# Branch projections of the gate phase: split float32r products for two of the three branches, with parts kept in aliased buffers

A Trainium2 kernel in raw Bass, reviewed for correctness before it was run.

## The reference

~~~python
import jax
import jax.numpy as jnp
from jax import lax
import numpy as np
D_MODEL = 1024
BATCH = 1
SEQ = 512
DEPTH = 1
DEC_BATCH = 8
DEC_SEQ = 4
PAST_LEN = 4096
PAGE_SIZE = 128
N_MEM = 256
EPS = 1e-6
ML_HEADS = 4
ML_DH = D_MODEL // 8
ML_W = ML_HEADS * ML_DH
ML_CONV = 4
ML_CHUNK = 64
RW_DH = 64
RW_HEADS = (D_MODEL // 2) // RW_DH
RW_W = RW_HEADS * RW_DH
RW_LORA_W = 64
RW_LORA_A = 64
RW_LORA_G = 128
RW_IN = 3 * RW_W + RW_LORA_W + RW_LORA_A + RW_LORA_G
RW_GN_EPS = 64e-5
XA_HEADS = 4
XA_DH = D_MODEL // 8
XA_W = XA_HEADS * XA_DH
N_BRANCH = 3
BR_W = D_MODEL // 2
IN_W = 2 * ML_W + ML_W + ML_W + 2 * ML_HEADS + RW_IN + XA_W + N_BRANCH * D_MODEL
PK_HEADS = 8
PK_NKEYS = 128
PK_N_EXP = PK_NKEYS * PK_NKEYS
PK_DKEY = 256
PK_TOPK = 16
PK_BLOCK = 128
kernel_name = 'hybrid_mlstm_rwkv7_memattn_peer_step'
def rmsnorm(x, g):
    x32 = x.astype(jnp.float32)
    y = x32 * lax.rsqrt(jnp.mean(x32 * x32, axis=-1, keepdims=True) + EPS)
    return y * g.astype(jnp.float32)
def head_layernorm(x, eps):
    x32 = x.astype(jnp.float32)
    mu = jnp.mean(x32, axis=-1, keepdims=True)
    xc = x32 - mu
    return xc * lax.rsqrt(jnp.mean(xc * xc, axis=-1, keepdims=True) + eps)
def heads(a, n):
    return a.reshape(a.shape[:-1] + (n, a.shape[-1] // n))
def split_points(sizes):
    pts, acc = [], 0
    for s in sizes[:-1]:
        acc += s
        pts.append(acc)
    return pts
def causal_conv(u, buf, w, b):
    T = u.shape[1]
    full = jnp.concatenate([buf.astype(u.dtype), u], axis=1)
    y = b + sum(full[:, j:j + T] * w[j] for j in range(ML_CONV))
    return y, full[:, T:]
def token_shift(u, prev, mu):
    shifted = jnp.concatenate([prev.astype(u.dtype)[:, None, :], u[:, :-1, :]], axis=1)
    return u + (shifted - u) * mu, u[:, -1, :]
def mlstm_chunkwise(q, k, v, i_pre, f_pre, C0, n0, m0):
    B, T, H, Dh = q.shape
    L = ML_CHUNK if T % ML_CHUNK == 0 else T
    nc = T // L
    def to_chunks(a):
        a = a.astype(jnp.float32).reshape((B, nc, L) + a.shape[2:])
        return jnp.moveaxis(jnp.moveaxis(a, 3, 2), 1, 0)
    xs = (to_chunks(q) * (Dh ** -0.5), to_chunks(k), to_chunks(v), to_chunks(i_pre),
          to_chunks(jax.nn.log_sigmoid(f_pre.astype(jnp.float32))))
    causal = jnp.tril(jnp.ones((L, L), dtype=bool))
    def step(carry, inp):
        C, n, m = carry
        qb, kb, vb, ib, lfb = inp
        cumf = jnp.cumsum(lfb, axis=-1)
        logw = jnp.where(causal, cumf[..., :, None] - cumf[..., None, :] + ib[..., None, :], -jnp.inf)
        b_inter = cumf + m[..., None]
        m_t = jnp.maximum(b_inter, jnp.max(logw, axis=-1))
        s = jnp.einsum('bhtd,bhsd->bhts', qb, kb) * jnp.exp(logw - m_t[..., None])
        inter = jnp.exp(b_inter - m_t)
        num = jnp.einsum('bhts,bhsd->bhtd', s, vb) + inter[..., None] * jnp.einsum('bhvk,bhtk->bhtv', C, qb)
        den = jnp.sum(s, axis=-1) + inter * jnp.einsum('bhk,bhtk->bht', n, qb)
        h = num / jnp.maximum(jnp.abs(den), jnp.exp(-m_t))[..., None]
        total = cumf[..., -1]
        logw_end = total[..., None] - cumf + ib
        m_new = jnp.maximum(total + m, jnp.max(logw_end, axis=-1))
        w_end = jnp.exp(logw_end - m_new[..., None])
        decay = jnp.exp(total + m - m_new)
        C_new = decay[..., None, None] * C + jnp.einsum('bhs,bhsv,bhsk->bhvk', w_end, vb, kb)
        n_new = decay[..., None] * n + jnp.einsum('bhs,bhsk->bhk', w_end, kb)
        return (C_new, n_new, m_new), h
    init = (C0.astype(jnp.float32), n0.astype(jnp.float32), m0.astype(jnp.float32))
    (C, n, m), hs = lax.scan(step, init, xs)
    h = jnp.transpose(hs, (1, 0, 3, 2, 4)).reshape(B, T, H, Dh)
    return h, C, n, m
def rwkv7_scan(r, w, k, v, a, b, S0):
    xs = tuple(jnp.moveaxis(t.astype(jnp.float32), 1, 0) for t in (r, w, k, v, a, b))
    def step(S, inp):
        rt, wt, kt, vt, at, bt = inp
        sa = jnp.einsum('bhvk,bhk->bhv', S, at)
        S = S * wt[:, :, None, :] + sa[..., None] * bt[:, :, None, :] + vt[..., None] * kt[:, :, None, :]
        return S, jnp.einsum('bhvk,bhk->bhv', S, rt)
    S, ys = lax.scan(step, S0.astype(jnp.float32), xs)
    return jnp.moveaxis(ys, 0, 1), S
def rwkv7_branch(u, shift0, S0, mu, w0, w2, a0, a2, g2, kk_w, ka_w, rk_w, ln_w, ln_b):
    B, T, _ = u.shape
    us, shift_new = token_shift(u, shift0, mu)
    r, k, v, wl, al, gl = jnp.split(us, split_points([RW_W, RW_W, RW_W, RW_LORA_W, RW_LORA_A, RW_LORA_G]), axis=-1)
    w_log = -jax.nn.softplus(-(w0 + jnp.tanh(wl) @ w2)) - 0.5
    decay = jnp.exp(-jnp.exp(w_log.astype(jnp.float32)))
    a = jax.nn.sigmoid(a0 + al @ a2)
    g = jax.nn.sigmoid(gl) @ g2
    kk = heads(k * kk_w, RW_HEADS).astype(jnp.float32)
    kk = kk * lax.rsqrt(jnp.maximum(jnp.sum(kk * kk, axis=-1, keepdims=True), 1e-24))
    k = k * (1.0 + (a - 1.0) * ka_w)
    rh, kh, vh, ah = heads(r, RW_HEADS), heads(k, RW_HEADS), heads(v, RW_HEADS), heads(a, RW_HEADS)
    y, S_new = rwkv7_scan(rh, heads(decay, RW_HEADS), kh, vh, -kk, kk * ah, S0)
    y = head_layernorm(y, RW_GN_EPS).reshape(B, T, RW_W) * ln_w + ln_b
    bonus = jnp.sum(rh * kh * rk_w, axis=-1, keepdims=True) * vh
    y = (y + bonus.reshape(B, T, RW_W)) * g
    return y, S_new, shift_new
def memory_kv(mem, g, w_k, w_v):
    m = rmsnorm(mem, g)
    return heads(m @ w_k, XA_HEADS), heads(m @ w_v, XA_HEADS)
def memory_attention(q, k, v):
    s = jnp.einsum('bthd,bshd->bhts', q.astype(jnp.float32), k.astype(jnp.float32)) * (XA_DH ** -0.5)
    p = jax.nn.softmax(s, axis=-1)
    return jnp.einsum('bhts,bshd->bthd', p, v.astype(jnp.float32))
def peer(x, w_q, sub_k1, sub_k2, u_tab, v_tab):
    shape = x.shape
    xt = x.reshape(-1, shape[-1])
    n_tok = xt.shape[0]
    n_blk = -(-n_tok // PK_BLOCK)
    xt = jnp.pad(xt, ((0, n_blk * PK_BLOCK - n_tok), (0, 0))).reshape(n_blk, PK_BLOCK, shape[-1])
    def block(xb):
        q = (xb @ w_q).reshape(PK_BLOCK, PK_HEADS, 2, PK_DKEY // 2).astype(jnp.float32)
        s1 = jnp.einsum('thd,kd->thk', q[:, :, 0], sub_k1.astype(jnp.float32))
        s2 = jnp.einsum('thd,kd->thk', q[:, :, 1], sub_k2.astype(jnp.float32))
        v1, i1 = lax.top_k(s1, PK_TOPK)
        v2, i2 = lax.top_k(s2, PK_TOPK)
        cand = (v1[..., :, None] + v2[..., None, :]).reshape(PK_BLOCK, PK_HEADS, PK_TOPK * PK_TOPK)
        cidx = (i1[..., :, None] * PK_NKEYS + i2[..., None, :]).reshape(PK_BLOCK, PK_HEADS, PK_TOPK * PK_TOPK)
        top, pos = lax.top_k(cand, PK_TOPK)
        eidx = jnp.take_along_axis(cidx, pos, axis=-1)
        gate = jax.nn.softmax(top, axis=-1)
        act = jax.nn.gelu(jnp.einsum('thkd,td->thk', u_tab[eidx], xb), approximate=False)
        return jnp.einsum('thk,thkd->td', gate * act, v_tab[eidx])
    out = lax.map(block, xt)
    return out.reshape(n_blk * PK_BLOCK, shape[-1])[:n_tok].reshape(shape)
def trunk_layer(x, mem_k, mem_v, C0, n0, m0, conv0, S0, shift0, lw):
    (norm_mix, w_in, ml_conv_w, ml_conv_b, ml_gate_b, ml_norm_w,
     rw_mu, rw_w0, rw_w2, rw_a0, rw_a2, rw_g2, rw_kk, rw_ka, rw_rk, rw_ln_w, rw_ln_b,
     w_branch, w_out, norm_ffn, pk_wq, pk_k1, pk_k2, pk_u, pk_v) = lw
    B, T, _ = x.shape
    h = rmsnorm(x, norm_mix)
    proj = h @ w_in
    qk_pre, ml_v, ml_o, ml_if, rw_pre, xa_q, gate_pre = jnp.split(
        proj, split_points([2 * ML_W, ML_W, ML_W, 2 * ML_HEADS, RW_IN, XA_W, N_BRANCH * D_MODEL]), axis=-1)
    qk, conv_new = causal_conv(qk_pre, conv0, ml_conv_w, ml_conv_b)
    ml_q, ml_k = jnp.split(jax.nn.silu(qk), 2, axis=-1)
    ml_if = ml_if + ml_gate_b
    h_ml, C_new, n_new, m_new = mlstm_chunkwise(
        heads(ml_q, ML_HEADS), heads(ml_k, ML_HEADS), heads(ml_v, ML_HEADS),
        ml_if[..., :ML_HEADS], ml_if[..., ML_HEADS:], C0, n0, m0)
    h_ml = jax.nn.sigmoid(ml_o) * (head_layernorm(h_ml, EPS).reshape(B, T, ML_W) * ml_norm_w)
    y_rw, S_new, shift_new = rwkv7_branch(rw_pre, shift0, S0, rw_mu, rw_w0, rw_w2, rw_a0, rw_a2, rw_g2,
                                          rw_kk, rw_ka, rw_rk, rw_ln_w, rw_ln_b)
    y_xa = memory_attention(heads(xa_q, XA_HEADS), mem_k, mem_v).reshape(B, T, XA_W)
    branches = jnp.stack([h_ml, y_rw, y_xa], axis=2)
    bproj = jnp.einsum('btnc,ncd->btnd', branches, w_branch)
    gates = jax.nn.sigmoid(gate_pre.reshape(B, T, N_BRANCH, D_MODEL))
    x = x + jnp.sum(gates * bproj, axis=2) @ w_out
    x = x + peer(rmsnorm(x, norm_ffn), pk_wq, pk_k1, pk_k2, pk_u, pk_v)
    return x, (C_new, n_new, m_new, conv_new, S_new, shift_new)
def setup_inputs(seed: int = 0) -> dict:
    key = jax.random.key(seed)
    ks = iter(jax.random.split(key, 48))
    f32 = jnp.float32
    def nrm(shape, scale):
        return jax.random.normal(next(ks), shape, f32) * scale
    def unif(shape, lo, hi):
        return jax.random.uniform(next(ks), shape, f32, lo, hi)
    L = DEPTH
    return {
        'x_prompt': nrm((BATCH, SEQ, D_MODEL), 1.0),
        'x_sample': nrm((DEC_BATCH, DEC_SEQ, D_MODEL), 1.0),
        'state_mlstm_C': nrm((L, DEC_BATCH, ML_HEADS, ML_DH, ML_DH), 0.3),
        'state_mlstm_n': nrm((L, DEC_BATCH, ML_HEADS, ML_DH), 0.3),
        'state_mlstm_m': nrm((L, DEC_BATCH, ML_HEADS), 1.0),
        'state_mlstm_conv': nrm((L, DEC_BATCH, ML_CONV - 1, 2 * ML_W), 1.0),
        'state_rwkv_S': nrm((L, DEC_BATCH, RW_HEADS, RW_DH, RW_DH), 0.3),
        'state_rwkv_shift': nrm((L, DEC_BATCH, RW_IN), 1.0),
        'cache_mem_k': nrm((L, DEC_BATCH, N_MEM, XA_HEADS, XA_DH), 1.0),
        'cache_mem_v': nrm((L, DEC_BATCH, N_MEM, XA_HEADS, XA_DH), 1.0),
        'mem_prompt': nrm((BATCH, N_MEM, D_MODEL), 1.0),
        'norm_mix': 1.0 + nrm((L, D_MODEL), 0.02),
        'w_in': nrm((L, D_MODEL, IN_W), D_MODEL ** -0.5),
        'ml_conv_w': nrm((L, ML_CONV, 2 * ML_W), 0.5),
        'ml_conv_b': nrm((L, 2 * ML_W), 0.02),
        'ml_gate_b': nrm((L, 2 * ML_HEADS), 0.3) + jnp.repeat(jnp.array([0.0, 3.0], f32), ML_HEADS),
        'ml_norm_w': 1.0 + nrm((L, ML_W), 0.02),
        'rw_mu': unif((L, RW_IN), 0.0, 1.0),
        'rw_w0': -1.5 + nrm((L, RW_W), 0.5),
        'rw_w2': nrm((L, RW_LORA_W, RW_W), 0.1),
        'rw_a0': nrm((L, RW_W), 0.1),
        'rw_a2': nrm((L, RW_LORA_A, RW_W), 0.1),
        'rw_g2': nrm((L, RW_LORA_G, RW_W), RW_LORA_G ** -0.5),
        'rw_kk': 1.0 + nrm((L, RW_W), 0.1),
        'rw_ka': 1.0 + nrm((L, RW_W), 0.1),
        'rw_rk': nrm((L, RW_HEADS, RW_DH), 0.1),
        'rw_ln_w': 1.0 + nrm((L, RW_W), 0.02),
        'rw_ln_b': nrm((L, RW_W), 0.02),
        'mem_norm': 1.0 + nrm((L, D_MODEL), 0.02),
        'w_mk': nrm((L, D_MODEL, XA_W), D_MODEL ** -0.5),
        'w_mv': nrm((L, D_MODEL, XA_W), D_MODEL ** -0.5),
        'w_branch': nrm((L, N_BRANCH, BR_W, D_MODEL), BR_W ** -0.5),
        'w_out': nrm((L, D_MODEL, D_MODEL), D_MODEL ** -0.5),
        'norm_ffn': 1.0 + nrm((L, D_MODEL), 0.02),
        'pk_wq': nrm((L, D_MODEL, PK_HEADS * PK_DKEY), D_MODEL ** -0.5),
        'pk_k1': nrm((L, PK_NKEYS, PK_DKEY // 2), (PK_DKEY // 2) ** -0.5),
        'pk_k2': nrm((L, PK_NKEYS, PK_DKEY // 2), (PK_DKEY // 2) ** -0.5),
        'pk_u': nrm((L, PK_N_EXP, D_MODEL), D_MODEL ** -0.5),
        'pk_v': nrm((L, PK_N_EXP, D_MODEL), 0.3),
        'norm_final': 1.0 + nrm((D_MODEL,), 0.02),
    }
def reference(x_prompt, x_sample, state_mlstm_C, state_mlstm_n, state_mlstm_m, state_mlstm_conv,
              state_rwkv_S, state_rwkv_shift, cache_mem_k, cache_mem_v, mem_prompt,
              norm_mix, w_in, ml_conv_w, ml_conv_b, ml_gate_b, ml_norm_w,
              rw_mu, rw_w0, rw_w2, rw_a0, rw_a2, rw_g2, rw_kk, rw_ka, rw_rk, rw_ln_w, rw_ln_b,
              mem_norm, w_mk, w_mv, w_branch, w_out, norm_ffn, pk_wq, pk_k1, pk_k2, pk_u, pk_v,
              norm_final):
    f32 = jnp.float32
    bp = x_prompt.shape[0]
    xp, xs = x_prompt, x_sample
    p_st, s_st = [], []
    for l in range(DEPTH):
        lw = (norm_mix[l], w_in[l], ml_conv_w[l], ml_conv_b[l], ml_gate_b[l], ml_norm_w[l],
              rw_mu[l], rw_w0[l], rw_w2[l], rw_a0[l], rw_a2[l], rw_g2[l], rw_kk[l], rw_ka[l], rw_rk[l],
              rw_ln_w[l], rw_ln_b[l], w_branch[l], w_out[l], norm_ffn[l],
              pk_wq[l], pk_k1[l], pk_k2[l], pk_u[l], pk_v[l])
        mk, mv = memory_kv(mem_prompt, mem_norm[l], w_mk[l], w_mv[l])
        xp, stp = trunk_layer(
            xp, mk, mv,
            jnp.zeros((bp, ML_HEADS, ML_DH, ML_DH), f32), jnp.zeros((bp, ML_HEADS, ML_DH), f32),
            jnp.zeros((bp, ML_HEADS), f32), jnp.zeros((bp, ML_CONV - 1, 2 * ML_W), f32),
            jnp.zeros((bp, RW_HEADS, RW_DH, RW_DH), f32), jnp.zeros((bp, RW_IN), f32), lw)
        p_st.append(stp + (mk, mv))
        xs, sts = trunk_layer(xs, cache_mem_k[l], cache_mem_v[l], state_mlstm_C[l], state_mlstm_n[l],
                              state_mlstm_m[l], state_mlstm_conv[l], state_rwkv_S[l], state_rwkv_shift[l], lw)
        s_st.append(sts)
    y_prompt = rmsnorm(xp, norm_final)
    y_sample = rmsnorm(xs, norm_final)
    def stk(sts, i):
        return jnp.stack([st[i] for st in sts])
    return (y_prompt, y_sample,
            stk(p_st, 0), stk(p_st, 1), stk(p_st, 2), stk(p_st, 3), stk(p_st, 4), stk(p_st, 5),
            stk(p_st, 6), stk(p_st, 7),
            stk(s_st, 0), stk(s_st, 1), stk(s_st, 2), stk(s_st, 3), stk(s_st, 4), stk(s_st, 5))
_drawn_inputs = setup_inputs
def setup_inputs(seed=0):
    import zlib
    import numpy as np
    out = dict(_drawn_inputs(seed))
    spreads = {}
    factors = {'ml_norm_w': 59.792,
     'rw_ln_w': 65.322,
     'rw_ln_b': 61.772,
     'mem_norm': 7.563,
     'norm_final': 20.092,
     'norm_ffn': 19.442,
     'cache_mem_k': 7.963,
     'cache_mem_v': 6.123,
     'rw_rk': 5.668}
    for name, (base, spread) in spreads.items():
        noise = np.random.default_rng([zlib.crc32(name.encode()), seed]).standard_normal(out[name].shape)
        drawn = base * np.exp(spread * noise) if base else spread * noise
        out[name] = jnp.asarray(drawn.astype(out[name].dtype))
    for name, factor in factors.items():
        out[name] = (out[name] * factor).astype(out[name].dtype)
    return out
~~~

## The kernel before

This version passed the check below.

Parts that the change does not touch are left out, as marked.

~~~python
from contextlib import ExitStack
import concourse.bass as bass
from concourse import mybir
F32 = mybir.dt.float32
F32R = mybir.dt.float32r
U32 = mybir.dt.uint32
I32 = mybir.dt.int32
ALU = mybir.AluOpType
ACT = mybir.ActivationFunctionType
AX_X = mybir.AxisListType.X
P = 128
D = 1024
DT = D // P
TP = 512
NB, NS = 8, 4
TS = NB * NS
T = TP + TS
NTT = TP // P + 1
MH = 4
RH, RD = 8, 64
RP = RH // 2
CH = 64
NC = TP // CH
NMEM = 256
NRW = 14
PH, PK, NK = 8, 16, 128
RSEQ = [12, 0, 4, 8, 1, 5, 9, 2, 6, 10, 3, 7, 11, 13]
EPS = 1e-6
GN_EPS = 64e-5
SCALE = float(P) ** -0.5
DECAY = -float.fromhex("0x1.368b2fc6f9609p-1")
LOW = -3.0e38
COLS = [(0, TP), (TP, TS)]
OFF_QK, OFF_V, OFF_O, OFF_IF, OFF_RW = 0, 1024, 1536, 2048, 2056
OFF_XQ = OFF_RW + NRW * P
OFF_GATE = OFF_XQ + 512
NW = 6
NSLOT = 4
VEC = {}
# ... lines 40 to 45 left out
NVEC = _at
RUNS = [(0, 1, 16), (1, 1, 8), (2, 2, 5), (4, 4, 3), (8, 8, 1)]
NCAND = sum(n * w for _, n, w in RUNS)
NGT = 128
ND = T - NGT
EB = 32
NEB = ND // EB
EQT = 4
NQT = NK // EQT
NOH = 4
NRING = 3
NAX = 4
NGR = 6
NGU = 3
TILES = {"M": (0, 10, 1), "P": (10, 11, 2), "R": (21, 7, 1), "N": (28, 8, 2), "G": (36, 58, 2), "Q": (94, 26, 2),
         "E": (120, 8, 2)}
E_FROM = 6
assert sum(n for _, n, _ in TILES.values()) == NK
PTILES = [(ND, NGT)] + [(c, min(P, ND - c)) for c in range(0, ND, P)]
NPT = len(PTILES)
LANDED = {0: 7, 1: 7, 2: 7, 3: 7, 6: 8, 7: 8, 4: 9, 5: 10}
# ... lines 67 to 70 left out
ACC_FROM = 16
HALF = T // 2
NCBLK = 2088
AFTER_YQ = 20800
MEMKV = 25088
AREN = 28400
AREN2 = 19200
def product_order():
# ... lines 79 to 87 left out
    for p in range(RP):
        nxt = [f"r{n}" for n in RSEQ[4 + 3 * p:7 + 3 * p]] + 2 * [""]
        o += [x for x in (f"w{p}", f"a{p}", nxt[0], f"kn{p}", nxt[1], f"bn{p}", nxt[2]) if x]
    inv = lambda i, j: [f"i{2 * i}_{j}", f"i{2 * i + 1}_{j}"]
    o += ["ab0", "nt0", "ab1", "nt1"]
    for j in range(1, 11):
        o += inv(0, j)
    for i in range(NC // 2):
        c, d, more = 2 * i, 2 * i + 1, i + 1 < NC // 2
        nxt = (lambda j: inv(i + 1, j)) if more else (lambda j: [])
        o += [f"ab{c + 2}", f"nt{c + 2}"] if more else []
        o += [f"tr{c}", f"u{c}"]
# ... lines 100 to 111 left out
    for n in range(DT):
        for j in range(3):
            o += [f"gb{n}_{j}", f"gg{n}_{j}"]
    o += [f"x{n}" for n in range(DT)]
    o += ["ms2", "pq0", "xt"]
# ... lines 117 to 119 left out
ORDER = product_order()
NO = {k: i for i, k in enumerate(ORDER)}
NPROD = len(ORDER)
def product_slots():
    slots, turns, n = {}, {}, [0] * NSLOT
    for i, k in enumerate(ORDER):
        slots[k], turns[k] = i % NSLOT, n[i % NSLOT]
        n[i % NSLOT] += 1
    return slots, turns, n
SLOT, TURN, MADE = product_slots()
def weight_stream():
    s = [("if", "w_in", 0, DT, OFF_IF, 8, "gf")]
    s += [(f"qk{n}", "w_in", 0, DT, OFF_QK + n * P, P, f"qk{n}") for n in range(8)]
    s += [(f"v{c}", "w_in", 0, DT, OFF_V + c * P, P, f"v{NTT - 1}") for c in range(4)]
    s += [(f"o{h}", "w_in", 0, DT, OFF_O + h * P, P, f"o{h}") for h in range(MH)]
    s += [(f"r{n}", "w_in", 0, DT, OFF_RW + n * P, P, f"r{n}") for n in RSEQ]
    s += [(f"mk{h}", "w_mk", 0, DT, h * P, P, f"mk{h}") for h in range(MH)]
    s += [(f"mv{c}", "w_mv", 0, DT, c * P, P, "mv1") for c in range(4)]
    s += [(f"xq{h}", "w_in", 0, DT, OFF_XQ + h * P, P, f"xq{h}") for h in range(MH)]
    for n in range(DT):
        for j in range(3):
            s += [(f"gb{n}_{j}", "w_branch", 4 * j, 4, n * P, P, f"gb{n}_{j}")]
            s += [(f"gg{n}_{j}", "w_in", 0, DT, OFF_GATE + j * D + n * P, P, f"gg{n}_{j}")]
    s += [(f"x{n}", "w_out", 0, DT, n * P, P, f"x{n}") for n in range(DT)]
    s += [(f"pq{i}", "wq", 0, DT, i * P, P, f"pq{i}") for i in range(16)]
    return s
WS = weight_stream()
WNO = {w[0]: i for i, w in enumerate(WS)}
SPLIT = [f"gg{n}_{j}" for n in range(DT) for j in range(3)] + [f"x{n}" for n in range(DT)]
def tile_chunk(i):
    first, n, _ = TILES["E"]
    if i >= first:
        return E_FROM + i - first
    return i if i < E_FROM else i + n
def tile_stores(phase, i):
    first, n, _ = TILES[phase]
    return 64 * ((first + n + 1 - i) // 2)
def part_slot(t, part):
    return 10 + 10 * t + part
def hots_slot(u):
    return part_slot(1, 0) + 24 + u * 75 // (8 * NEB)
def units_slot(u):
    return hots_slot(u) + 2
def copy_slot(u):
    return hots_slot(u) + 3
def units_at(slot_of, s):
    return [u for u in range(8 * NEB) if slot_of(u) == s]
def dotted_by(s):
    first, even, early = part_slot(0, 9) + 5, part_slot(NPT - 1, 9) + 3, 26
    if s < even:
        return max(0, s - first) * early // (even - first)
    return min(P, early + (s - even) * (P - early) // (NK - 2 - even))
def dot_slot(j):
    return min(s for s in range(NK) if dotted_by(s + 1) > j)
def gathered_by(e):
    return min(P, max(0, (e - ACC_FROM) * P // (NK - 2 - ACC_FROM)))
def bc(ap, axis, n):
    a = ap.unsqueeze(axis)
    shape = list(a.shape)
    shape[axis] = n
    return a.to_broadcast(shape)
class Steps:
    def __init__(self, eng, own):
        self.eng, self.own, self.n = eng, own, {}
    def __call__(self, ins, sem=None):
        sem = self.own if sem is None else sem
        k = id(sem)
        self.n[k] = self.n.get(k, 0) + 1
        ins.then_inc(sem, 1)
        self.eng.wait_ge(sem, self.n[k])
def hybrid_layer(nc, a, o):
    ctx = ExitStack()
    with ctx:
        def sb(name, shape, dt=F32, stack=ctx):
            return stack.enter_context(nc.sbuf_tensor(name, shape, dt))
        sems = {}
        def S(name):
            if name not in sems:
                sems[name] = ctx.enter_context(nc.semaphore(name))
            return sems[name]
        XT = sb("XT", [P, DT, T])
        vec = sb("vec", [P, NVEC])
        ident = sb("ident", [P, P])
        ones = sb("ones", [P, P])
        iota = sb("iota", [P, P])
        rstd = sb("rstd", [P, T])
        warm = sb("warm", [P, 1])
        early = ExitStack()
        CBLK = sb("CBLK", [P, NCBLK], stack=early)
        HT = sb("HT", [P, DT, T], stack=early)
        W = sb("W", [P, NW, DT, P], stack=early)
        BR = sb("BR", [P, 12, T], stack=early)
        part = ExitStack()
        arena = sb("arena", [P, AREN], stack=part)
        part.close()
        SGB = sb("SGB", [P, 3, T], stack=part)
        TMP = sb("TMP", [P, 2, T], stack=part)
        YM = sb("YM", [P, 2, T], stack=part)
        DH, DL, YH, YL = [sb(n, [P, DT, T], F32R, part) for n in ("DH", "DL", "YH", "YL")]
        GWH, GWL = [sb(n, [P, 2, DT, P], F32R, part) for n in ("GWH", "GWL")]
        part.close()
        early.close()
        AX = sb("AX", [P, NAX, ND])
        IT = sb("IT", [P, 3, ND])
        WGT, GATG, ACTG = [sb(n, [P, P]) for n in ("WGT", "GATG", "ACTG")]
        EIDX = sb("EIDX", [P, 2, P], U32)
        GU = [sb(f"GU{i}", [P, D]) for i in range(NGU - 1)]
        spare = NCBLK + DT * T - NAX * ND - 3 * ND - 5 * P - (NGU - 1) * D
        assert spare >= 0
        sb("spare", [P, spare])
        HI, LO_ = [sb(n, [P, NRING, DT * P], F32R) for n in ("HI", "LO")]
        XH, XL = [sb(n, [P, DT, ND], F32R, part) for n in ("XH", "XL")]
        OH = sb("OH", [P, NOH, 2, 4, P], stack=part)
        part.close()
        sb("XHL", [P, 2 * DT * ND], stack=part)
        TQ = sb("TQ", [P, 4, D], stack=part)
        part.close()
        GROW = sb("GROW", [P, NGR, D], stack=part)
        ACC = sb("ACC", [P, 2, D], stack=part)
        part.close()
        YO = sb("YO", [P, DT, T], stack=part)
        part.close()
        sb("XHLOH", [P, 2 * DT * ND + NOH * 8 * P])
        RAW = sb("RAW", [P, NRING, DT * P])
        XTOK = sb("XTOK", [P, D])
        GU.append(sb(f"GU{NGU - 1}", [P, D]))
        arena2 = sb("arena2", [P, AREN2], stack=part)
        part.close()
        GST = sb("GST", [P, 2, P, EB])
        GQ = sb("GQ", [P, 2, NEB, EQT, EB])
        AIN = sb("AIN", [P, NAX, ND])
        WH, WL = [sb(n, [P, NRING, ND], F32R) for n in ("WH", "WL")]
        PS = ctx.enter_context(nc.psum_tensor("PS", [P, NSLOT, 2, 512], F32))
        def carve(at, *shapes, arena=arena):
            out = []
            for shape in shapes:
                n = 1
                for d in shape:
                    n *= d
                v = arena[:, at:at + n]
                if len(shape) > 1:
                    names = "abcd"[:len(shape)]
                    v = v.rearrange("p (" + " ".join(names) + ") -> p " + " ".join(names),
                                    **{names[i]: shape[i] for i in range(len(shape) - 1)})
                out.append(v)
                at += n
# ... lines 266 to 272 left out
        top = arena[:, low + D:low + 2 * D]
        chunk_rest = BR[:, 4:12].rearrange("p a b -> p (a b)")[:, 3 * D:4 * D]
        before_chunks = [BR[:, 4:12].rearrange("p a b -> p (a b)")[:, i * D:(i + 1) * D] for i in range(4)]
        beside_norm = [arena[:, AFTER_YQ + i * D:AFTER_YQ + (i + 1) * D] for i in range(4)]
        tile_in = {"M": [arena[:, low:low + D]], "P": before_chunks[0:2], "R": [chunk_rest], "N": beside_norm[0:2],
# ... lines 278 to 285 left out
        KVT = arena[:, 0:NB * 129]
        CV = DD.rearrange("p a b -> p (a b)")[:, 0:2 * T].rearrange("p (a b) -> p a b", a=2)
        rows = BR[0:MH, 4:12]
        IR, FR, LR, FC, GR, MR, MT, EM = [rows[:, i, :] for i in range(8)]
        ONR, WG = EM, LR
# ... lines 291 to 297 left out
        ZB, AKM, RM, _ = carve(bt, (2, 9, RP, CH), (4, RP, CH), (4, 2, RP, CH))
        TR, U0S, US, INV, _ = carve(0, (2, 3, RP, CH), (RP, RD), (RP, RD), (4, RP, CH),
                                    arena=BR[:, 4:12].rearrange("p a b -> p (a b)"))
        ABS, QSS, MS, XS, AM, UVS, BKTS, UVE, at_s = carve(
            bt, (RH, 2 * TS), (RH, TS), (RH, TS), (RH, TS), (2, RP, NB, TS), (RH, RD), (RP, P), (2, NB, RD))
        YC, YQ, at_n = carve(bt, (T,), (T,))
        assert at_s <= MEMKV and at_n <= AFTER_YQ and AFTER_YQ + 4 * D <= MEMKV
        MEM, MN = [BR[:, i:i + 4].rearrange("p a b -> p (a b)")[:, 0:DT * NMEM].rearrange("p (k t) -> p k t", k=DT)
                   for i in (8, 4)]
        XQ = BR[:, 8:12]
# ... lines 308 to 318 left out
        table_a = nc.dram_tensor("table_a", [NK, P, ND], F32, kind="Internal").ap()
        u_rows = nc.dram_tensor("u_rows", [NK, P, 4, 2 * P], F32, kind="Internal").ap()
        gate_table = nc.dram_tensor("gate_table", [NQT, P, NEB * EQT * EB], F32, kind="Internal").ap()
        mm = S("mm")
        ev = [S(f"ev{i}") for i in range(NSLOT)]
        wl = [S(f"wl{i}") for i in range(NW)]
        bar = S("bar")
        def slot(key):
            return PS[:, SLOT[key]]
        def take(eng, key):
            eng.wait_ge(mm, NO[key] + 1)
            return slot(key)
        def give(eng, ins, key):
# ... lines 332 to 352 left out
        def _(sp):
# ... lines 354 to 357 left out
            for i, (_, name, k0, nk, c0, wd, _) in enumerate(WS):
                if i >= NW:
                    sp.wait_ge(mm, NO[WS[i - NW][6]] + 1)
                src = a[name][k0 * P:(k0 + nk) * P, c0:c0 + wd].rearrange("(k p) n -> p k n", p=P)
                sp.dma_start(W[:, i % NW, 0:nk, 0:wd], src).then_inc(wl[i % NW], 16)
            sp.wait_ge(bar, 12)
            def load_raw(s):
# ... lines 365 to 381 left out
            stores = {copy_slot(8 * k + 7) + 4: k for k in range(NEB)}
            assert len(stores) == NEB and max(stores) < NK
            for s in range(NK):
                load_raw(s)
# ... lines 386 to 407 left out
        def _(pool):
# ... lines 409 to 515 left out
            turn_tiles("R")
            pool.wait_ge(mm, NO[f"y{NC - 1}"] + 1)
            pool.dma_start(MEM, a["memT"].rearrange("(k p) t -> p k t", p=P)).then_inc(S("in0"), 16)
            pool.wait_ge(S("rwin"), 2 * NRW)
            pool.dma_start(o["shift"], LO).then_inc(S("out"), 16)
            pool.wait_ge(S("stnew"), NC)
            pool.dma_start(o["S"], ST[:, NC % 2]).then_inc(S("out"), 16)
            pool.wait_ge(mm, NO[f"ss{RP - 1}"] + 1)
            turn_tiles("N")
            pool.wait_ge(S("s0new"), RP)
# ... lines 526 to 565 left out
        def _(act):
# ... lines 567 to 715 left out
            for i in range(NC // 2):
                c, d, more = 2 * i, 2 * i + 1, i + 1 < NC // 2
                nxt = lambda j: [inverse_copy(c + 2 + z, j) for z in range(2) if more]
                turned(c)
                nxt(1)
# ... lines 721 to 756 left out
            def probs_turned(h):
                ps = take(act, f"at{h}")
                if h:
                    act.wait_ge(mm, NO[f"ao{h - 1}"] + 1)
                out_of(f"at{h}", PAT, ps, ACT.Copy)
                act.sem_inc(S("pat"), 1)
            def attended(h):
                ps = take(act, f"ao{h}")
                out_of(f"ao{h}", BR[:, 8 + h, 0:TP], ps[:, 0, :], ACT.Copy)
            exponentials(0)
            exponentials(1)
            probs_turned(0)
            exponentials(2)
            attended(0)
            probs_turned(1)
            exponentials(3)
            attended(1)
            probs_turned(2)
            attended(2)
            exponentials(MH)
            probs_turned(3)
            attended(3)
            for h in range(MH):
                ps = take(act, f"do{h}")
                out_of(f"do{h}", BR[:, 8 + h, TP:T], ps[:, 0, 0:TS], ACT.Copy)
            barrier(act, 2)
            def weight_high(i):
                w = WNO[SPLIT[i]]
                act.wait_ge(wl[w % NW], 16 * (w // NW + 1))
                if i >= 2:
                    act.wait_ge(mm, NO[SPLIT[i - 2]] + 1)
                nc.scalar.activation(GWH[:, i % 2], W[:, w % NW], ACT.Copy).then_inc(S("gwhi"), 1)
            def merged_high(n):
                act.wait_ge(S("merged"), n + 1)
                nc.scalar.activation(YH[:, n, :], YM[:, n % 2, :], ACT.Copy).then_inc(S("yhi"), 1)
            weight_high(0)
            for k in range(DT):
                nc.scalar.activation(DH[:, k, :], HT[:, k, :], ACT.Copy).then_inc(S("dhi"), 1)
            for i in range(3 * DT):
                weight_high(i + 1)
                if i >= 3:
                    act.wait_ge(S("gated"), i - 2)
                both(SPLIT[i], SGB[:, i % 3, :], ACT.Sigmoid, S("sgb"))
                if i and i % 3 == 0:
                    merged_high(i // 3 - 1)
            merged_high(DT - 1)
            for n in range(DT):
                if n + 1 < DT:
                    weight_high(3 * DT + n + 1)
                act.wait_ge(ev[SLOT[f"x{n}"]], TURN[f"x{n}"] + 1)
                f(HT[:, n, :], XT[:, n, :], ACT.Square, S("sq"))
            barrier(act, 3)
            table_for_root(HT[:, DT - 1, 0:1])
            for c in range(2):
                root(3 + c, c * HALF, HALF)
            def high(s):
                act.wait_ge(S(f"raw{s % NRING}"), 16 * (s // NRING + 1))
                if s >= NRING:
                    act.wait_ge(S("pu"), s - NRING + 1)
                elif s == 0:
                    act.wait_ge(mm, NO["pq15"] + 1)
                nc.scalar.activation(HI[:, s % NRING], RAW[:, s % NRING], ACT.Copy).then_inc(S("hi"), 1)
            for i in range(2 * PH + 1):
                if i < 2 * PH:
                    both(f"pq{i}", QT[:, i % 3, :], ACT.Copy, S("pqe"))
                if i == 2 * PH - 1:
                    high(0)
                    high(1)
# ... lines 825 to 842 left out
                if 1 <= i <= DT:
                    nc.scalar.activation(XH[:, i - 1, :], HT[:, i - 1, 0:ND], ACT.Copy).then_inc(S("xhi"), 1)
            def weighted_high(e):
                if e >= NRING:
# ... lines 847 to 871 left out
            def copy_unit(u):
                k = u // 8
                if u % 8 == 0 and k >= 2:
                    act.wait_ge(S(f"gw{k % 2}"), 16 * (k // 2))
                act.wait_ge(S("ohf"), u + 1)
# ... lines 877 to 907 left out
        def _(pe):
# ... lines 909 to 917 left out
            def turn(out, in_):
                n = in_.shape[0]
                return nc.tensor.transpose(out, in_, ident[0:n, 0:n])
            def weights(key):
                i = WNO[key]
                pe.wait_ge(wl[i % NW], 16 * (i // NW + 1))
                return W[:, i % NW]
            def both(ps, lhs, src, nk, m=P, cols=((0, HALF), (HALF, HALF)), ready=None):
                for part, (c0, n) in enumerate(cols):
# ... lines 927 to 930 left out
                return ins
            def project(key, src, nk=DT, wkey=None, ready=None):
                w = weights(wkey or key)
                ps = room(key)
                both(ps, lambda k: w[:, k, :], src, nk, ready=ready).then_inc(mm, 1)
            def exact(out, w, x, first, last):
                (wh, wlo), (xh, xlo) = w, x
                for c in range(2):
# ... lines 939 to 944 left out
            def over_rows(ps, x, first=True, last=True):
                for c in range(2):
                    ins = mul(ps[:, c, 0:HALF], ones[:], x[:, c * HALF:(c + 1) * HALF], first, last)
                return ins
            ht = lambda k: HT[:, k, :]
            pe.wait_ge(S("const"), 1)
            pe.wait_ge(S("hn"), HN0)
            over_rows(room("ms0"), HT[:, 0, :]).then_inc(mm, 1)
            w = weights("if")
            for i, key in enumerate(("gi", "gf")):
                ps = room(key)
                both(ps, lambda k: w[:, k, i * MH:(i + 1) * MH], ht, DT, MH, ready=None if i else HN0).then_inc(mm, 1)
            for n in range(8):
                project(f"qk{n}", ht)
            for t in range(NTT):
                c0, m = tcols(t)
                ps = room(f"v{t}")
                for c in range(4):
                    w = weights(f"v{c}")
                    for k in range(DT):
                        ins = mul(ps[0:m, 0, c * P:(c + 1) * P], HT[:, k, c0:c0 + m], w[:, k, :], k == 0, k == DT - 1)
                ins.then_inc(mm, 1)
            pe.wait_ge(S("const"), 2)
# ... lines 968 to 975 left out
            def keys_turned(h):
                ps = room(f"mb{h}")
                both(ps, lambda k: sel[:, h, :], lambda k: MR, 1, P, COLS)
                mul(ps[:, 1, TS:2 * TS], sel[:, h, :], EI[0:MH]).then_inc(mm, 1)
                pe.wait_ge(S("silu"), 8)
# ... lines 981 to 1040 left out
            for p in range(RP):
                if p == 0:
                    pe.wait_ge(S("tanh"), 1)
                ps = room(f"w{p}")
                both(ps, lambda k: WA[0:64, p * P:(p + 1) * P], lambda k: TW[0:64], 1).then_inc(mm, 1)
                ps = room(f"a{p}")
                both(ps, lambda k: WA[64:P, p * P:(p + 1) * P], lambda k: RW[64:P, 12, :], 1).then_inc(mm, 1)
                nxt = RSEQ[4 + 3 * p:7 + 3 * p]
                for i in range(3):
                    if i < len(nxt):
                        project(f"r{nxt[i]}", ht)
                    if i < 2:
                        pe.wait_ge(S("kk2"), 2 * p + i + 1)
                        ps = room(f"{('kn', 'bn')[i]}{p}")
                        both(ps, lambda k: blk[:], lambda k: (SQB, SQR)[i], 1).then_inc(mm, 1)
            halves_ = [slice(0, CH), slice(CH, P)]
            def pair_scores(ps, c, pairs):
# ... lines 1058 to 1264 left out
            for p in range(RP):
                if p == 0:
                    pe.wait_ge(S("ysum"), 1)
                ps = room(f"ym{p}")
                both(ps, lambda k: blk[:], lambda k: RW[:, 4 + p, :], 1).then_inc(mm, 1)
                if p:
                    project(f"xq{p - 1}", ht)
                else:
                    memory_values(0)
                pe.wait_ge(S("yq"), p + 1)
                ps = room(f"yv{p}")
                both(ps, lambda k: blk[:], lambda k: YQ, 1).then_inc(mm, 1)
                if p == 0:
                    memory_values(1)
                elif p == RP - 1:
                    project(f"xq{p}", ht)
                ps = room(f"g{p}")
                both(ps, lambda k: G2[:, p * P:(p + 1) * P], lambda k: RW[:, 13, :], 1).then_inc(mm, 1)
            pe.wait_ge(S("mkv"), MH + 2)
            pe.wait_ge(S("xq"), MH)
# ... lines 1285 to 1321 left out
            probs_turned(2)
            sample_scores(3)
            attend(2)
            probs_turned(3)
            attend(3)
            pe.wait_ge(S("soft"), MH + 1)
            ps = room("dt")
            for s in range(2):
                ins = turn(ps[:, 0, s * P:(s + 1) * P], PD[:, 0, s * P:(s + 1) * P])
            ins.then_inc(mm, 1)
            for h in range(MH):
                pe.wait_ge(S("masked"), h + 2)
                pe.wait_ge(S(f"ldvv{h // 2}"), 16)
                ps = room(f"do{h}")
                for b in range(NB):
                    for s in range(2):
                        ins = mul(ps[:, 0, 0:TS], VBM[:, h, (b * 2 + s) * P:(b * 2 + s + 1) * P], PM[:, s, h, b, :],
                                  b + s == 0, b + s == NB)
                ins.then_inc(mm, 1)
            barrier(pe, 2)
            def project_split(key, hi, lo):
                i = SPLIT.index(key)
                pe.wait_ge(S("gwlo"), i + 1)
                ps = room(key)
                for k in range(DT):
                    ins = exact(ps, (GWH[:, i % 2, k, :], GWL[:, i % 2, k, :]), (hi[:, k, :], lo[:, k, :]), k == 0, k == DT - 1)
                ins.then_inc(mm, 1)
            for n in range(DT):
                for j in range(3):
                    project(f"gb{n}_{j}", lambda k: BR[:, 4 * j + k, :], 4)
                    if n + j == 0:
                        pe.wait_ge(S("dlo"), 1)
                    project_split(f"gg{n}_{j}", DH, DL)
            pe.wait_ge(S("ylo"), DT)
            for n in range(DT):
                project_split(f"x{n}", YH, YL)
            pe.wait_ge(S("hn"), HN2)
            over_rows(room("ms2"), HT[:, 0, :]).then_inc(mm, 1)
            barrier(pe, 3)
            pe.wait_ge(S("in1"), 48)
            for i in range(2 * PH + 1):
                if i < 2 * PH:
                    project(f"pq{i}", ht, ready=None if i else HN2)
                if i == 0:
                    ps = room("xt")
                    for k in range(DT):
                        ins = turn(ps[:, k // 4, (k % 4) * P:(k % 4 + 1) * P], HT[:, k, ND:T])
                    ins.then_inc(mm, 1)
                if i:
                    pe.wait_ge(S("pqe"), i)
                    ps = room(f"ps{i - 1}")
                    for t, (c0, m) in enumerate(PTILES):
                        r, at = score_at(t)
                        ins = mul(ps[0:m, r, at:at + P], QT[:, (i - 1) % 3, c0:c0 + m], KSEL[:, (i - 1) % 2, :])
                    ins.then_inc(mm, 1)
            def first_products(s):
                pe.wait_ge(S("lo"), s + 1)
# ... lines 1379 to 1389 left out
            def second_products(e):
# ... lines 1391 to 1394 left out
                for i, d in enumerate((0, 1, 6, 7, 2, 3, 4, 5) if final else (6, 7, 4, 5, 0, 1, 2, 3)):
                    if final and i == 6:
                        turn_sums()
                    if e == 0 and d < 6 and d % 2 == 0:
                        pe.wait_ge(S("af"), NK - 2 + {4: 0, 0: 1, 2: 2}[d])
                    ps = PS[:, d // 2, d % 2, 0:ND]
# ... lines 1401 to 1445 left out
        def _(dve):
# ... lines 1447 to 1514 left out
            for i in range(4):
                dve.wait_ge(S("sq"), i + 1)
                add_square(HT[:, 2 * i, :], HT[:, 2 * i + 1, :])
                if i:
                    add_square(HT[:, 0, :], HT[:, 2 * i, :], i == 3)
            norm(0, XT, HT, "norm_mix", 0)
            dve.wait_ge(S("in3"), 16)
            dve.wait_ge(S("in2"), 16)
# ... lines 1523 to 1526 left out
            dve.wait_ge(S("ls"), 1)
            stt(FR, FR, 0.0, LR, ALU.min, ALU.subtract)
            step(dve.tensor_tensor_scan(FC[:, 0:TP], ONR[:, 0:TP], FR[:, 0:TP], 0.0, ALU.mult, ALU.add))
            fs, gs, ms_, lf = [x[:, TP:T].rearrange("p (b t) -> p b t", b=NB) for x in (FC, GR, MR, FR)]
            copy(fs[:, :, 0], lf[:, :, 0])
            for j in range(1, NS):
                tt(fs[:, :, j], fs[:, :, j - 1], lf[:, :, j], ALU.add)
            tt(GR, IR, FC, ALU.subtract)
            step(dve.tensor_tensor_scan(MR[:, 0:TP], GR[:, 0:TP], GR[:, 0:TP], 0.0, ALU.max, ALU.max))
            tt(ms_[:, :, 0], M0[0:MH], gs[:, :, 0], ALU.max)
# ... lines 1537 to 1690 left out
            shift(NRW - 1)
            split = lambda x: x.rearrange("p (b a) n -> p a b n", a=2)
            banks = lambda ps, m, n: ps[0:m, :, 0:RP * n].rearrange("p a (b n) -> p a b n", b=RP)
            bank = lambda ps, i, n=CH: ps[0:n, i, 0:RH * n].rearrange("p (h n) -> p h n", h=RH)
            pairs = lambda x: x.rearrange("p (a b) -> p a b", a=RP)
            def chunk_start(c):
                z = c % 2
# ... lines 1698 to 1730 left out
            def chunk_state(c):
                ps = take(dve, f"st{c}")
                new = ST[:, (c + 1) % 2]
                if c:
                    dve.wait_ge(mm, NO[f"y{c - 1}"] + 1)
                give(dve, dve.tensor_tensor(new, pairs(ps[:, 0, 0:RP * RD]), ST[:, c % 2], ALU.add), f"st{c}")
                tt(new, new, bc(WE[:, :, c], 2, RD), sem=S("stnew"))
# ... lines 1738 to 1744 left out
            for i in range(NC // 2):
                c, d, more = 2 * i, 2 * i + 1, i + 1 < NC // 2
                nxt = lambda j: [inverse_sum(c + 2 + z, j) for z in range(2) if more]
                if more:
                    chunk_start(c + 2)
# ... lines 1750 to 1805 left out
            for p in range(RP):
                full(f"ym{p}", lambda x: dve.scalar_tensor_tensor(out=halves(YC), in0=x, scalar=-1.0 / RD,
                                                                      in1=halves(RW[:, 4 + p, :]), op0=ALU.mult, op1=ALU.add))
                tt(YQ, YC, YC, sem=S("yq"))
                turn_tile("N")
                full(f"yv{p}", lambda x: dve.tensor_scalar(halves(rstd), x, 1.0 / RD, GN_EPS, ALU.mult, ALU.add))
                step(dve.reciprocal(rstd[:], rstd[:]), S("yv"))
                if p + 1 < RP:
# ... lines 1814 to 1817 left out
                tt(YC, YC, RW[:, p, :], ALU.add)
                full(f"g{p}", lambda x: dve.tensor_tensor(halves(BR[:, 4 + p, :]), x, halves(YC), ALU.mult))
                if p + 2 == RP:
                    turn_tile("N")
            def below_max(h):
# ... lines 1823 to 1827 left out
                tally(c1[:, 0:q], src, ALU.max)
                ins = dve.tensor_tensor(dst, src, bc(c1[:, 0:q], 2, NMEM), ALU.subtract)
                if h < MH:
                    give(dve, ins, f"as{h}")
# ... lines 1832 to 1844 left out
            below_max(0)
            below_max(1)
            dve.wait_ge(S("xq"), MH)
            for h in range(MH):
                tt(XM[:, h], bc(XQ[:, h, TP:T], 1, NB), bmask[:], sem=S("masked") if h == MH - 1 else None)
            normalise(0)
            below_max(2)
            sample_scored(0)
            normalise(1)
            below_max(3)
            sample_scored(1)
            normalise(2)
            sample_scored(2)
            sample_scored(3)
            below_max(MH)
            normalise(3)
            normalise(MH)
            ps = take(dve, "dt")
            give(dve, dve.tensor_copy(PT3, ps[:, 0, 0:2 * P].rearrange("p (a b) -> p a b", a=2)), "dt")
            for h in range(MH):
                for s in range(2):
                    tt(PM[:, s, h], bc(PT3[:, s, h * TS:(h + 1) * TS], 1, NB), bmask[:], sem=S("masked") if s else None)
            barrier(dve, 2)
            def weight_rest(i):
                dve.wait_ge(S("gwhi"), i + 1)
                dve.tensor_tensor(GWL[:, i % 2], W[:, WNO[SPLIT[i]] % NW], GWH[:, i % 2].bitcast(F32),
                                  ALU.subtract).then_inc(S("gwlo"), 1)
            def merged_rest(n):
                dve.wait_ge(S("yhi"), n + 1)
                dve.tensor_tensor(YL[:, n, :], YM[:, n % 2, :], YH[:, n, :].bitcast(F32), ALU.subtract).then_inc(S("ylo"), 1)
            weight_rest(0)
            for k in range(DT):
                dve.wait_ge(S("dhi"), k + 1)
                ins = dve.tensor_tensor(DL[:, k, :], HT[:, k, :], DH[:, k, :].bitcast(F32), ALU.subtract)
            ins.then_inc(S("dlo"), 1)
            for i in range(3 * DT):
                n, j = i // 3, i % 3
                weight_rest(i + 1)
                dve.wait_ge(S("sgb"), i + 1)
                dst = TMP[:, i % 2, :] if j else YM[:, n % 2, :]
                full(f"gb{n}_{j}", lambda x: dve.tensor_tensor(halves(dst), x, halves(SGB[:, i % 3, :]), ALU.mult))
                dve.sem_inc(S("gated"), 1)
                if i < 22:
                    turn_tile("G")
                if j:
                    tt(YM[:, n % 2, :], YM[:, n % 2, :], dst, ALU.add, S("merged") if j == 2 else None)
                if i and j == 0:
                    merged_rest(n - 1)
                if i < 22:
                    turn_tile("G")
                if i in (5, 8, 11, 14, 17, 20):
                    turn_tile("G")
            merged_rest(DT - 1)
            for i in range(3 * DT + 1, len(SPLIT)):
                weight_rest(i)
                turn_tile("G")
                n = i - 3 * DT - 1
                full(f"x{n}", lambda x: dve.tensor_tensor(halves(XT[:, n, :]), x, halves(XT[:, n, :]), ALU.add))
                if n >= 2:
                    dve.wait_ge(S("sq"), 5 + n)
                    add_square(HT[:, 0, :], HT[:, n - 1, :])
            turn_tile("G")
            n = DT - 1
            full(f"x{n}", lambda x: dve.tensor_tensor(halves(XT[:, n, :]), x, halves(XT[:, n, :]), ALU.add))
            for n in (DT - 2, DT - 1):
                dve.wait_ge(S("sq"), 5 + n + 1)
                add_square(HT[:, 0, :], HT[:, n, :], n == DT - 1)
            barrier(dve, 3)
            norm(2, XT, HT, "norm_ffn", 3)
            def top16(sets, between):
                for x, _, vals, _ in sets:
# ... lines 1916 to 1933 left out
            def low_part(s):
                dve.wait_ge(S("hi"), s + 1)
                dve.tensor_tensor(LO_[:, s % NRING], RAW[:, s % NRING], HI[:, s % NRING].bitcast(F32),
                                  ALU.subtract).then_inc(S("lo"), 1)
            for i in range(2 * PH - 2):
                if i == 2 * PH - 3:
# ... lines 1940 to 1942 left out
                if 1 <= i <= DT:
                    dve.wait_ge(S("xhi"), i)
                    ins = dve.tensor_tensor(XL[:, i - 1, :], HT[:, i - 1, 0:ND], XH[:, i - 1, :].bitcast(F32), ALU.subtract)
                    if i == DT:
                        ins.then_inc(S("xsplit"), 1)
# ... lines 1948 to 1955 left out
            def weighted_low(e):
                dve.wait_ge(S("wh"), e + 1)
                dve.tensor_tensor(WL[:, e % NRING], AIN[:, e % NAX], WH[:, e % NRING].bitcast(F32),
                                  ALU.subtract).then_inc(S("wlo"), 1)
            def candidate_sums(t):
                m = PTILES[t][1]
# ... lines 1962 to 1986 left out
            def candidate_rows(t):
# ... lines 1988 to 1990 left out
                for x, base in ((p8, 8), (p5, 14), (p3, 22), (p1, 38)):
                    ins = dve.tensor_scalar(x, flat, base, 0, ALU.subtract, ALU.max)
                step(ins)
                dve.tensor_scalar(p5, p5, 13, None, ALU.mult)
# ... lines 1995 to 2003 left out
            def candidate_cols(t):
# ... lines 2005 to 2012 left out
                tt(r0, r0, rb, ALU.min)
                tt(BFX[0:m, t % 2], BFX[0:m, t % 2], r0, ALU.subtract)
                tt(GAT[0:m, t % 2], TOP[0:m], bc(TOP[0:m, :, 0], 2, PK), ALU.subtract, S("gx"))
            def place_hots(t, i):
                m = PTILES[t][1]
# ... lines 2018 to 2124 left out
OUTS = {"yT": (D, T), "cn": (P, MH, P + 1), "cns": (P, MH, NB, P + 1), "m": (MH, 1 + NB), "conv": (P, 8, 27),
        "S": (P, RP, RD), "Ss": (P, RP, NB, RD), "shift": (P, NRW, 9), "mk": (P, MH, NMEM), "mv": (P, 2, 512)}
def kernel(**inputs):
# ... lines 2128 to 2162 left out
    for name, w in data.items():
        arrays[f"in_{name}"] = np.ascontiguousarray(w)
        a[name] = nc.dram_tensor(f"in_{name}", arrays[f"in_{name}"].shape, F32, kind="ExternalInput").ap()
    for name, shape in OUTS.items():
        o[name] = nc.dram_tensor(f"out_{name}", shape, F32, kind="ExternalOutput").ap()
# ... lines 2168 to 2186 left out
~~~

## The change

In the gate phase the products `gb{n}_{j}` multiplied plain fp32 branches by plain fp32 weights. For `n >= 1` and the first two branches, the change uses the high/low float32r scheme that `gg` and `x` already use. It needs no new SBUF. The branches' high parts go into `HT`, which is free once `DH` and `DL` exist, and the low parts replace `BR` in place. A branch weight fills only half of its slot in `W`, so its high part takes the other half and its low part replaces the weight.

~~~diff
--- before.py
+++ after.py
@@ -144,8 +144,9 @@
     s += [(f"pq{i}", "wq", 0, DT, i * P, P, f"pq{i}") for i in range(16)]
     return s
 WS = weight_stream()
 WNO = {w[0]: i for i, w in enumerate(WS)}
+PARTED = [f"gb{n}_{j}" for n in range(1, DT) for j in range(2)]
 SPLIT = [f"gg{n}_{j}" for n in range(DT) for j in range(3)] + [f"x{n}" for n in range(DT)]
 def tile_chunk(i):
     first, n, _ = TILES["E"]
     if i >= first:
@@ -203,14 +204,16 @@
         ones = sb("ones", [P, P])
         iota = sb("iota", [P, P])
         rstd = sb("rstd", [P, T])
         warm = sb("warm", [P, 1])
-        early = ExitStack()
+        early, part = ExitStack(), ExitStack()
         CBLK = sb("CBLK", [P, NCBLK], stack=early)
+        HTR, WR, BRR = [sb(n, shape, F32R, part) for n, shape in (("HTR", [P, DT, T]), ("WR", [P, NW, DT, P]),
+                                                                  ("BRR", [P, 12, T]))]
+        part.close()
         HT = sb("HT", [P, DT, T], stack=early)
         W = sb("W", [P, NW, DT, P], stack=early)
         BR = sb("BR", [P, 12, T], stack=early)
-        part = ExitStack()
         arena = sb("arena", [P, AREN], stack=part)
         part.close()
         SGB = sb("SGB", [P, 3, T], stack=part)
         TMP = sb("TMP", [P, 2, T], stack=part)
@@ -785,16 +788,29 @@
                 act.wait_ge(wl[w % NW], 16 * (w // NW + 1))
                 if i >= 2:
                     act.wait_ge(mm, NO[SPLIT[i - 2]] + 1)
                 nc.scalar.activation(GWH[:, i % 2], W[:, w % NW], ACT.Copy).then_inc(S("gwhi"), 1)
+            def branch_high(j):
+                act.wait_ge(S("dlo"), 1)
+                for k in range(4 * j, 4 * j + 4):
+                    nc.scalar.activation(HTR[:, k, :], BR[:, k, :], ACT.Copy).then_inc(S("bhi"), 1)
+            def branch_weight_high(key):
+                w = WNO[key]
+                act.wait_ge(wl[w % NW], 16 * (w // NW + 1))
+                nc.scalar.activation(WR[:, w % NW, 4:8], W[:, w % NW, 0:4], ACT.Copy).then_inc(S("gbhi"), 1)
             def merged_high(n):
                 act.wait_ge(S("merged"), n + 1)
                 nc.scalar.activation(YH[:, n, :], YM[:, n % 2, :], ACT.Copy).then_inc(S("yhi"), 1)
             weight_high(0)
             for k in range(DT):
                 nc.scalar.activation(DH[:, k, :], HT[:, k, :], ACT.Copy).then_inc(S("dhi"), 1)
             for i in range(3 * DT):
+                key = f"gb{(i + 1) // 3}_{(i + 1) % 3}"
+                if key in PARTED:
+                    branch_weight_high(key)
                 weight_high(i + 1)
+                if i < 2:
+                    branch_high(i)
                 if i >= 3:
                     act.wait_ge(S("gated"), i - 2)
                 both(SPLIT[i], SGB[:, i % 3, :], ACT.Sigmoid, S("sgb"))
                 if i and i % 3 == 0:
@@ -1345,11 +1361,23 @@
                 ps = room(key)
                 for k in range(DT):
                     ins = exact(ps, (GWH[:, i % 2, k, :], GWL[:, i % 2, k, :]), (hi[:, k, :], lo[:, k, :]), k == 0, k == DT - 1)
                 ins.then_inc(mm, 1)
+            def project_parted(n, j):
+                key = f"gb{n}_{j}"
+                pe.wait_ge(S("gblo"), PARTED.index(key) + 1)
+                pe.wait_ge(S("blo"), 4 * j + 4)
+                ps, w = room(key), WR[:, WNO[key] % NW]
+                for k in range(4):
+                    x = (HTR[:, 4 * j + k, :], BRR[:, 4 * j + k, :])
+                    ins = exact(ps, (w[:, 4 + k, :], w[:, k, :]), x, k == 0, k == 3)
+                ins.then_inc(mm, 1)
             for n in range(DT):
                 for j in range(3):
-                    project(f"gb{n}_{j}", lambda k: BR[:, 4 * j + k, :], 4)
+                    if n and j < 2:
+                        project_parted(n, j)
+                    else:
+                        project(f"gb{n}_{j}", lambda k: BR[:, 4 * j + k, :], 4)
                     if n + j == 0:
                         pe.wait_ge(S("dlo"), 1)
                     project_split(f"gg{n}_{j}", DH, DL)
             pe.wait_ge(S("ylo"), DT)
@@ -1868,8 +1896,17 @@
             def weight_rest(i):
                 dve.wait_ge(S("gwhi"), i + 1)
                 dve.tensor_tensor(GWL[:, i % 2], W[:, WNO[SPLIT[i]] % NW], GWH[:, i % 2].bitcast(F32),
                                   ALU.subtract).then_inc(S("gwlo"), 1)
+            def branch_rest(j):
+                dve.wait_ge(mm, NO[f"gb0_{j}"] + 1)
+                for k in range(4 * j, 4 * j + 4):
+                    dve.wait_ge(S("bhi"), k + 1)
+                    dve.tensor_tensor(BRR[:, k, :], BR[:, k, :], HT[:, k, :], ALU.subtract).then_inc(S("blo"), 1)
+            def branch_weight_rest(key):
+                x = W[:, WNO[key] % NW]
+                dve.wait_ge(S("gbhi"), PARTED.index(key) + 1)
+                dve.tensor_tensor(WR[:, WNO[key] % NW, 0:4], x[:, 0:4], x[:, 4:8], ALU.subtract).then_inc(S("gblo"), 1)
             def merged_rest(n):
                 dve.wait_ge(S("yhi"), n + 1)
                 dve.tensor_tensor(YL[:, n, :], YM[:, n % 2, :], YH[:, n, :].bitcast(F32), ALU.subtract).then_inc(S("ylo"), 1)
             weight_rest(0)
@@ -1878,13 +1915,18 @@
                 ins = dve.tensor_tensor(DL[:, k, :], HT[:, k, :], DH[:, k, :].bitcast(F32), ALU.subtract)
             ins.then_inc(S("dlo"), 1)
             for i in range(3 * DT):
                 n, j = i // 3, i % 3
+                key = f"gb{(i + 1) // 3}_{(i + 1) % 3}"
+                if key in PARTED:
+                    branch_weight_rest(key)
                 weight_rest(i + 1)
                 dve.wait_ge(S("sgb"), i + 1)
                 dst = TMP[:, i % 2, :] if j else YM[:, n % 2, :]
                 full(f"gb{n}_{j}", lambda x: dve.tensor_tensor(halves(dst), x, halves(SGB[:, i % 3, :]), ALU.mult))
                 dve.sem_inc(S("gated"), 1)
+                if i < 2:
+                    branch_rest(i)
                 if i < 22:
                     turn_tile("G")
                 if j:
                     tt(YM[:, n % 2, :], YM[:, n % 2, :], dst, ALU.add, S("merged") if j == 2 else None)
~~~

## The check

The check is the build for the chip, then a run in the instruction-level simulator with its race detector on. The run must end, and the outputs must be finite and agree with the reference within bounds. The ways it can end:

A. it passes
B. a data race: two accesses to the same memory (SBUF, PSUM or DRAM) that nothing orders, a PSUM bank conflict among them
C. a semaphore race: a wait that different increments can meet, or an increment or clear that is not ordered with a wait and can change what the wait sees
D. deadlock or hang: instructions wait on each other for ever, whether the build finds the cycle, the simulator stops, or the run times out
E. NaN or inf turns up in an output or on the way
F. wrong values: finite, but they differ from the reference by more than the check allows
G. a read of memory that was never written or still holds another tile's data, or an access out of bounds
H. the build refuses the kernel: no space, an operand or instruction that the hardware rules do not allow, or a check of the builder such as low-precision accumulation
I. the chip stops the program with an error

## The review, before the run

**Aliased handles (least trusted).** `HTR`, `WR` and `BRR` are allocated after `CBLK` and released by `part.close()`. `HT`, `W` and `BR` follow with the same shapes, order and 4-byte size. Values now pass between handles: ACT writes `HTR` and DVE reads `HT`. The addresses must therefore coincide exactly. The file already relies on stack allocation (`XHL`, `spare`), and SBUF is addressed memory, so they do. Every float32r operand is written through an F32R handle.

**HT.** `branch_high` overwrites rows 0..7.
- The earlier readers are ACT's `DH` copies and DVE's `DL` subtractions. `act.wait_ge(S("dlo"), 1)` follows the last `DL`, and DVE waited `dhi` 1..8 before it. PE's older reads lie before barrier 2.
- `gg` reads only `DH` and `DL`.
- The next writer is the `Square` in the `x` phase. It waits on `ev` of `x{n}`, which DVE gives after `mm`, and PE issues that product after `gb7_1`.
- The hidden "G" tile buffers run through the `x` phase. `HT[:, n, :]` receives every square there, so those tiles cannot sensibly live in `HT`.

**BR.** `branch_rest(j)` overwrites rows 4j..4j+3.
- PE's fp32 read in `gb0_j` is closed by `dve.wait_ge(mm, NO[f"gb0_{j}"] + 1)`. ACT's read is closed by `bhi >= k + 1`.
- `bhi` and `blo` each count 4 after j=0 and 8 after j=1. PE waits `blo >= 4 * j + 4`, which is 4 or 8.
- Rows 8..11 stay plain, and `gb{n}_2` still uses `project`.

**Weight slots.** `PARTED` has 14 keys, in the order in which ACT and DVE meet them (i = 2, 3, 5, 6, ..., 21). `gbhi` and `gblo` therefore reach index + 1 exactly.
- ACT waits `wl` before reading 0:4 and writing 4:8. That load was issued after `mm` of the occupant six earlier, so the old 4:8 readers are done.
- DVE overwrites 0:4 only after `gbhi`, so ACT's read has finished.
- PE waits `gblo`. The next load waits for `mm` of this `gb` key. That orders DMA after PE, DVE and ACT, including `x0`, which takes the slot of `gb7_0`.
- PE no longer waits `wl` for these keys, but ACT → DVE → PE carries the order.

**Deadlock.** At the top of trip i, ACT needs the load of gb(i+1), and so product gb(i-2). That product needs the weight parts DVE made in trip i-3 and slots freed by trip i-4.
- DVE's wait at trip i needs ACT's trip i top. That needs gg(i-1), and its parts were made by DVE in trip i-2.
- `branch_high(0)` waits `dlo`, which DVE reaches with only `gwhi` 1 and `dhi`, both already issued.
- `branch_rest(i)` waits on copies that ACT issues before the sigmoid DVE has already waited for.
- `gb1_0` needs `gblo` 1 from DVE trip 2, which depends on nothing later than `gg0_1`. `merged_rest` still waits on an ACT step that needs no later DVE work. No cycle.

**Semaphores.** Each of `bhi`, `blo`, `gbhi` and `gblo` has a single incrementing engine, and all waits are monotone.

**Layouts.** `exact` receives (high, low) on both sides: `w[:, 4 + k, :]` with `w[:, k, :]`, and `HTR` with `BRR`. Its output uses the two-bank `HALF` layout that `full` reads. `first` and `last` follow k = 0 and k = 3. PSUM slots and product order are unchanged.

**In-place subtraction.** Input and output cover the same elements in the same order, so no shifted overlap occurs. All operands start at partition 0. No DVE operation reads these results afterwards.

**Uninitialised reads.** `WR` 0:8 is written in full before PE reads it. `BRR` is read only in rows 0:8, and `HTR` is filled in rows 0:8.

**Numerics.** The split loses about what the `x` products already lose on the same path, so the later top-16 choice should see comparable noise. Large branch norms (about 60) scale value and error alike. A marginal swap in the selection is a small risk.

Chances: A 87%, B 3%, C 1%, D 2%, E 1%, F 3%, G 1%, H 2%, I 0%.

Forecast: A.

## The result

The version read memory that it had not written, or went out of bounds.

~~~text
RuntimeError: Attempt to read data for sbuf tensor HT (id: 17) accessed memory that's potentially conflicting with
  - HTR (line 195, 
~~~

## The repair

A later version passed the same check. Against the failing version:

~~~diff
--- before.py
+++ after.py
@@ -1895,23 +1895,24 @@
             barrier(dve, 2)
             def weight_rest(i):
                 dve.wait_ge(S("gwhi"), i + 1)
                 dve.tensor_tensor(GWL[:, i % 2], W[:, WNO[SPLIT[i]] % NW], GWH[:, i % 2].bitcast(F32),
                                   ALU.subtract).then_inc(S("gwlo"), 1)
             def branch_rest(j):
                 dve.wait_ge(mm, NO[f"gb0_{j}"] + 1)
                 for k in range(4 * j, 4 * j + 4):
                     dve.wait_ge(S("bhi"), k + 1)
-                    dve.tensor_tensor(BRR[:, k, :], BR[:, k, :], HT[:, k, :], ALU.subtract).then_inc(S("blo"), 1)
+                    dve.tensor_tensor(BRR[:, k, :], BR[:, k, :], HTR[:, k, :].bitcast(F32), ALU.subtract).then_inc(S("blo"), 1)
             def branch_weight_rest(key):
                 x = W[:, WNO[key] % NW]
                 dve.wait_ge(S("gbhi"), PARTED.index(key) + 1)
-                dve.tensor_tensor(WR[:, WNO[key] % NW, 0:4], x[:, 0:4], x[:, 4:8], ALU.subtract).then_inc(S("gblo"), 1)
+                dve.tensor_tensor(WR[:, WNO[key] % NW, 0:4], x[:, 0:4],
+                                  WR[:, WNO[key] % NW, 4:8].bitcast(F32), ALU.subtract).then_inc(S("gblo"), 1)
             def merged_rest(n):
                 dve.wait_ge(S("yhi"), n + 1)
                 dve.tensor_tensor(YL[:, n, :], YM[:, n % 2, :], YH[:, n, :].bitcast(F32), ALU.subtract).then_inc(S("ylo"), 1)
             weight_rest(0)
             for k in range(DT):
                 dve.wait_ge(S("dhi"), k + 1)
                 ins = dve.tensor_tensor(DL[:, k, :], HT[:, k, :], DH[:, k, :].bitcast(F32), ALU.subtract)
             ins.then_inc(S("dlo"), 1)
             for i in range(3 * DT):
~~~

## Which parts matter

Each of these was run through the same check:

- only the part of the repair at lines 1904 to 1904 (from `dve.tensor_tensor(BRR[:, k, :], BR[:, k, :], HT[:, k, :], ALU.subtract`) of the failing version: read memory that it had not written, or went out of bounds ("RuntimeError: Attempt to read data for sbuf tensor W (id: 18) accessed memory that's potentially conflicting with /   - WR (line 195, ")
- only the part of the repair at lines 1908 to 1908 (from `dve.tensor_tensor(WR[:, WNO[key] % NW, 0:4], x[:, 0:4], x[:, 4:8], ALU`) of the failing version: read memory that it had not written, or went out of bounds, as before

## Why

**The fault.** `HTR`, `WR` and `BRR` are second handles over the bytes of `HT`, `W` and `BR`. They are allocated after `CBLK`, released by `part.close()`, and followed by allocations of the same shapes in the same order. Sharing the space is accepted. The fault is passing a value across it: one engine writes through one handle and another engine reads the same bytes through the other.

This happens in two places:

- ACT writes `nc.scalar.activation(HTR[:, k, :], BR[:, k, :], ACT.Copy)`. DVE then runs `dve.tensor_tensor(BRR[:, k, :], BR[:, k, :], HT[:, k, :], ALU.subtract)`. The last operand names `HT`, but `HTR` wrote those bytes last.
- ACT writes `WR[:, w % NW, 4:8]`. DVE then subtracts `x[:, 4:8]`, where `x = W[:, WNO[key] % NW]`.

**Order of events.** On DVE's trip `i = 0` the next key is `gb0_1`, which is not in `PARTED`, so no branch weight is handled. DVE waits for `sgb`, gates `gb0_0` and calls `branch_rest(0)`. It waits for `mm` and `bhi`, both satisfiable, and then reads `HT[:, 0, :]`.

The semaphores order this read correctly after ACT's write. The simulator still refuses it, because the bytes now belong to `HTR`: "Attempt to read data for sbuf tensor HT (id: 17) accessed memory that's potentially conflicting with" `HTR`. The "line 195" in the message is the `return` in the helper `sb`, where `HTR` and the other SBUF tensors shown are allocated. It therefore does not locate the read.

`branch_weight_rest` is first called at the top of trip `i = 2`, for `gb1_0`. In DVE's program order the `HT` read therefore comes first.

**What the runs of parts decide.** With only line 1904 repaired, the complaint moves to `W` against `WR`, which is the second place. With only line 1908 repaired, the check fails as before. Both edits are needed, and each removes one cross-handle read.

**Why the repair works.** `HTR[:, k, :].bitcast(F32)` and `WR[:, WNO[key] % NW, 4:8].bitcast(F32)` read through the handle that wrote, with the dtype viewed as fp32. The other operands, the destinations and every semaphore are unchanged.

`x[:, 0:4]` may stay on `W`, because the DMA wrote those bytes through `W`. Slot reuse shows that the check goes by the last writer. `gb{n}_0` is item 43 + 6n of the stream, so it always takes slot 1. There, `WR` writes for `gb1_0` are followed by the load of `gb2_0` through `W` and by ACT's read of `W[:, w % NW, 0:4]`. The repaired version passes with that sequence.

By the layout in the code, the old and the new operand name the same bytes. The repair therefore satisfies the checker's bookkeeping and leaves the arithmetic alone.

**Not settled.** The message is cut off after "line 195,". No printed line names the row or instruction refused; `branch_rest(0)` with `k = 0` comes from program order. No run compares the values that the failing version would have produced.

## On a chip

Probably harmless on a chip: the allocation order puts both handles at the same addresses, and the reads are ordered by `bhi` and `gbhi`, so DVE would read the right bytes. The Trainium skill's page "SBUF — State Buffer" describes an operand as a start address with steps and counts, which leaves no place for a handle's name; this was not run on a chip.

## The review in hindsight

The review named the right place as least trusted and then closed it with the wrong test. It wrote: "Values now pass between handles: ACT writes `HTR` and DVE reads `HT`. The addresses must therefore coincide exactly." It went on: "SBUF is addressed memory, so they do." This assumed that equal addresses are enough. Whether the simulator accepts a read through a handle that did not write the bytes was never checked.

Its precedent, `XHL` and `spare`, only holds space and passes no value between handles. The following sentence, "Every float32r operand is written through an F32R handle", checks writes and leaves DVE's reads through `HT` and `W` unexamined. The "Uninitialised reads" paragraph likewise lists only PE's reads through the new handles.

The neighbouring lines show the safe form: `GWH[:, i % 2].bitcast(F32)`, `DH[:, k, :].bitcast(F32)` and `YH[:, n, :].bitcast(F32)` all read the handle that wrote. The two new subtractions are the odd ones out.

The ordering, the semaphore counts and the slot reuse were judged soundly. The repair leaves all of them unchanged and passes.

## What to carry to other kernels

When two tensors share the same SBUF bytes, check for every read which handle wrote those bytes last, and read through that handle. Equal addresses and correct semaphores do not satisfy this simulator, which refused both reads through the other name here. To view the bytes in another dtype, use `.bitcast(...)` on the writing handle. After repairing one such read, look for its siblings: each of the two reads here failed the check by itself.
